# A change to a kernel

A Trainium2 kernel in Tile. Each change is traced through the code before it is run; then its result is given, and at the end why.

## The inputs

From the reference program:

~~~python
D_MODEL = 1024
BATCH = 1
SEQ = 512
DEPTH = 1
GRID_W = 64
CTX_LEN = 256
N_HEADS = 8
HEAD_DIM = 128
D_GDN = N_HEADS * HEAD_DIM
CONV_K = 5
GDN_CHUNK = 64
SGU_GROUPS = 8
SGU_GROUP_DIM = 128
D_SGU = SGU_GROUPS * SGU_GROUP_DIM
SGU_CHUNK = 128
ROWS_PER_CHUNK = SGU_CHUNK // GRID_W
N_EXPERT_GROUPS = 4
EXPERTS_PER_GROUP = 8
N_EXPERTS = N_EXPERT_GROUPS * EXPERTS_PER_GROUP
TOP_K = 2
D_EXPERT = 256
N_MOD = 6
EPS = 1e-6
COL_BETA = 3 * D_GDN
COL_A = COL_BETA + 2 * N_HEADS
COL_Z = COL_A + 2 * N_HEADS
COL_U = COL_Z + D_GDN
COL_V = COL_U + D_SGU
COL_GATE = COL_V + D_SGU
D_IN = COL_GATE + 2 * D_MODEL
kernel_name = 'hybrid_gdn_sgu_hmoe_dit_block'
~~~

The reference program's inputs, by name, type and shape:

~~~text
x: float32 [1, 512, 1024]
c: float32 [1, 1024]
ctx: float32 [1, 256, 1024]
c_ctx: float32 [1024]
ada_w: float32 [1, 1024, 6144]
ada_b: float32 [1, 6144]
norm_mix_g: float32 [1, 1024]
w_in: float32 [1, 1024, 8224]
conv_w: float32 [1, 5, 3072]
a_log: float32 [1, 2, 8]
dt_bias: float32 [1, 2, 8]
gdn_norm_g: float32 [1, 128]
sgu_ln_g: float32 [1, 1024]
sgu_ln_b: float32 [1, 1024]
sgu_w: float32 [1, 8, 128, 128]
sgu_b: float32 [1, 8, 128]
w_branch_a: float32 [1, 1024, 1024]
w_branch_b: float32 [1, 1024, 1024]
w_out: float32 [1, 1024, 1024]
norm_ffn_g: float32 [1, 1024]
router_group_w: float32 [1, 1024, 4]
router_group_b: float32 [1, 4]
router_expert_w: float32 [1, 1024, 32]
router_expert_b: float32 [1, 32]
expert_w1: float32 [1, 32, 1024, 256]
expert_w3: float32 [1, 32, 1024, 256]
expert_w2: float32 [1, 32, 256, 1024]
final_norm_g: float32 [1024]
~~~

## The kernel

This version passes the check below. Parts that the changes do not touch are left out, as marked.

~~~python
from contextlib import ExitStack
import numpy as np
import concourse.bass as bass
import concourse.tile as tile
from concourse import bass_utils, mybir
from concourse import bacc as _bacc
from concourse._compat import with_exitstack
F32 = mybir.dt.float32
F32R = mybir.dt.float32r
I32 = mybir.dt.int32
U32 = mybir.dt.uint32
AF = mybir.ActivationFunctionType
ALU = mybir.AluOpType
PSUM = bass.MemoryType.PSUM
DRAM = bass.MemoryType.DRAM
MUL, ADD, SUB = ALU.mult, ALU.add, ALU.subtract
D = 1024
KT = 8
T = 512
TC = 256
H = 8
NP = 4
NCC, NLC = 2, 4
NCH = NCC + NLC
NM, NML = 2 * NCH, 2 * NLC
CAP = 128
NS, NB, NW = 5, 15, 5
NR = 32 - NS
NL = NR - NB
BASE = CAP * (NS + NB)
YROWS = BASE + 64 * NL
EPS = 1e-6
TZ, TU, TV, TG = 24, 32, 40, 48
def bc(ap, axis, n):
    shape = list(ap.shape)
    idx = [slice(None)] * len(shape)
    idx.insert(axis, None)
    shape.insert(axis, n)
    return ap[tuple(idx)].to_broadcast(shape)
class K:
    def __init__(self, ctx, tc, I, O):
        self.ctx, self.tc, self.nc, self.I, self.O = ctx, tc, tc.nc, I, O
        self.q = 0
        self.chain, self.cpos, self.pace_of = [], 0, 4
    def pool(self, name, bufs=1, space=None, es=None):
        kw = {} if space is None else {"space": space}
        return (es or self.ctx).enter_context(self.tc.tile_pool(name=name, bufs=bufs, **kw))
    def mm3(self, ps, wh, wl, xh, xl, kts=KT, first=True, last=True):
        mm = lambda *a, **k: self.pace(self.nc.tensor.matmul(*a, **k))
        for kt in range(kts):
            mm(ps, wh(kt), xh(kt), start=first and kt == 0, stop=False)
            mm(ps, wh(kt), xl(kt), start=False, stop=False)
            mm(ps, wl(kt), xh(kt), start=False, stop=last and kt == kts - 1)
    ER, ER2, EY, HB = 8, 8, 4, 2
    PIECES, XL = ((0, 32), (32, 48), (48, 64), (64, 96), (96, 128)), (3,)
    PACE, LAG, LEAD = (4, 4, 4, 4), 2, (180, 120, 60, 60)
    def after(self, op, first):
        self.tc.add_manual_dep(op.ins, first.ins.name, mybir.DependencyInfo(mybir.DependencyClass.NoSync, mybir.DependencyReason.DATA),
                               reason="order")
    def pace(self, mm):
        g = int(self.cpos // self.pace_of) - self.LAG
        self.cpos += 1
        if 0 <= g < len(self.chain):
            self.tc.add_manual_dep(mm.ins, self.chain[g].name,
                                   mybir.DependencyInfo(mybir.DependencyClass.NoSync, mybir.DependencyReason.DATA),
                                   reason="scan first")
        return mm
    def consts(self):
        nc, I = self.nc, self.I
        c, k = self.c, self.k
        self.ident = c.tile([128, 128], F32, name="ident")
# ... lines 72 to 74 left out
        self.ones = c.tile([128, 128], F32, name="ones")
        nc.gpsimd.memset(self.ones, 1.0)
        self.mup = c.tile([128, 128], F32, name="mup")
        nc.gpsimd.affine_select(out=self.mup, in_=self.ones, compare_op=ALU.is_ge, fill=0.0, base=0,
                                pattern=[[1, 128]], channel_multiplier=-1)
        self.mdn = c.tile([128, 128], F32, name="mdn")
        nc.gpsimd.affine_select(out=self.mdn, in_=self.ones, compare_op=ALU.is_ge, fill=0.0, base=0,
                                pattern=[[-1, 128]], channel_multiplier=1)
        self.eps = c.tile([128, 1], F32, name="eps")
# ... lines 84 to 87 left out
    def ld(self, name, shape, pool, eng):
        t = pool.tile(shape, F32, name=name)
        eng.dma_start(t, self.I[name])
        return t
    def split(self, hi, lo, src, lo_eng=None):
        nc = self.nc
        a = nc.scalar.copy(hi, src)
        b = (lo_eng or nc.vector).tensor_tensor(lo, src, hi.bitcast(F32), op=SUB)
        return a, b
    def ada_piece(self, r, kt, k, ps, pool, tag, bufs):
        nc = self.nc
        w = pool.tile([128, 2, 512], F32, tag=tag, bufs=bufs, name="adaw")
        (nc.gpsimd if r == 0 and k == 0 else nc.sync).dma_start(w, self.I["adaw"][r, kt, k])
        for g in range(2 * k, 2 * k + 2):
            nc.tensor.matmul(ps[32 * g:32 * g + 32], self.cc_s[:, kt, :], w[:, g % 2, :],
                             start=kt == 0, stop=kt == KT - 1, tile_position=(0, 32 * g))
    def ada_end(self, r, ps, pool):
        nc = self.nc
        sb = pool.tile([128, 512], F32, tag="stage", bufs=2, name="ada_sb")
        self.ada_op = nc.scalar.copy(sb, ps)
        pt = self.ps.tile([128, 4, 128], F32, tag="wx", bufs=2, name="ada_pt")
# ... lines 109 to 111 left out
        m = self.c.tile([128, nr, 16], F32, name=f"mod{r}")
# ... lines 113 to 117 left out
    def ada_rest(self):
        for r in (1, 2):
            ps = self.psc.tile([128, 512], F32, tag="wc", name="ada_ps")
            for kt in range(KT):
                for k in range(2):
                    self.ada_piece(r, kt, k, ps, self.wp, "raw", 3)
                    if kt == KT - 1 and k == 1:
                        self.mods[r] = self.ada_end(r, ps, self.wp)
                    yield
    def rms_rows(self, xt, n, pool, pfx):
        nc = self.nc
        ps = self.ps.tile([128, 512], F32, tag="ms", bufs=2, name=pfx + "ss")
        acc = pool.tile([128, n], F32, name=pfx + "sum")
        for kt in range(KT):
            sq = acc if kt == 0 else pool.tile([128, n], F32, tag=pfx + "sq", bufs=3, name=pfx + "sq")
# ... lines 133 to 136 left out
        r = pool.tile([128, n], F32, tag=pfx + "rstd", name=pfx + "rstd")
# ... lines 138 to 140 left out
    def modulate(self, kt, xt, sc, sh, hi, lo, n, pool, pfx, dve, lo_eng):
        nc = self.nc
        h = pool.tile([128, n], F32, tag=pfx + "mh", bufs=2, name=pfx + "mh")
        if dve:
            nc.vector.tensor_scalar(h, xt[:, kt, :], sc[:, kt:kt + 1], sh[:, kt:kt + 1], op0=MUL, op1=ADD)
        else:
            nc.scalar.activation(h, xt[:, kt, :], AF.Identity, scale=sc[:, kt:kt + 1], bias=sh[:, kt:kt + 1])
        return self.split(hi[:, kt, :], lo[:, kt, :], h, lo_eng)
    def start(self):
        nc, I, c = self.nc, self.I, self.c
        es = ExitStack()
        sp = self.pool("start", es=es)
        xt = sp.tile([128, KT, T], F32, name="xt")
        ct = sp.tile([128, KT, TC], F32, name="ct")
# ... lines 155 to 158 left out
        self.cc_s = c.tile([128, KT, 32], F32, name="cc_s")
        nc.scalar.activation(self.cc_s, self.cc, AF.Silu)
        ps = self.ps.tile([128, 512], F32, tag="wx", bufs=2, name="ada_ps0")
# ... lines 162 to 176 left out
        for k in range(2):
            s = c.tile([128, KT], F32, name=f"sc{k}")
# ... lines 179 to 187 left out
    def wtile(self, src, n=128):
        nc = self.nc
        t = lambda tag, dt, bufs: self.wp.tile([128, KT, 128], dt, tag=tag, bufs=bufs, name=tag)[:, :, :n]
        raw, wh, wl = t("raw", F32, 3), t("wh", F32R, 2), t("wl", F32R, 2)
        nc.sync.dma_start(raw, src)
        self.q += 1
        ops = self.split(wh, wl, raw, nc.gpsimd if self.q % 3 == 0 else nc.vector)
        if self.q <= 2:
            for op, first in zip(ops, self.first[self.q - 1]):
                self.after(op, first)
        return (lambda kt: wh[:, kt, :]), (lambda kt: wl[:, kt, :])
    def proj_x(self, w, ps, hi=None, lo=None):
        hi = self.xhi if hi is None else hi
        lo = self.xlo if lo is None else lo
        self.mm3(ps, w[0], w[1], lambda kt: hi[:, kt, :], lambda kt: lo[:, kt, :])
    def proj_c(self, w, ps):
        self.mm3(ps, w[0], w[1], lambda kt: self.chi[:, kt, :], lambda kt: self.clo[:, kt, :])
    def gates(self):
        nc, c = self.nc, self.c
        es = ExitStack()
        gp = self.pool("gates", es=es)
        w = self.wtile(self.I["wba"], 48)
        px = self.ps.tile([128, 512], F32, tag="wx", bufs=2, name="ba_x")
        pc = self.psc.tile([128, 256], F32, tag="wc", name="ba_c")
        self.proj_c(w, pc[0:48])
        self.proj_x(w, px[0:48])
        raw = gp.tile([48, TC + T], F32, name="ba_raw")
        nc.scalar.copy(raw[:, :TC], pc[0:48])
        nc.scalar.copy(raw[:, TC:], px[0:48])
        pt = self.ps.tile([128, NCH, 32], F32, tag="ms", bufs=2, name="ba_t")
# ... lines 218 to 221 left out
        a = gp.tile([128, 8, NCH, 2], F32, name="a")
        nc.vector.tensor_tensor(by_n(a), cols(0), bc(self.dtb, 1, NCH), op=ADD)
        beta = c.tile([128, 8, NCH, 2], F32, name="beta")
        nc.scalar.activation(by_n(beta), cols(1), AF.Sigmoid)
        self.beta = beta
        W = NCH * 16
        fl = lambda t: t.rearrange("p x n h -> p (x n h)")
        ab = gp.tile([128, W], F32, name="ab")
        nc.scalar.activation(ab, fl(a), AF.Abs)
        e = gp.tile([128, W], F32, name="e")
        nc.scalar.activation(e, ab, AF.Exp, scale=-1.0)
        z = gp.tile([128, W], F32, name="z")
# ... lines 234 to 236 left out
        z2 = gp.tile([128, W], F32, name="z2")
        nc.vector.tensor_tensor(z2, z, z, op=MUL)
        q = gp.tile([128, W], F32, name="qp")
# ... lines 240 to 244 left out
        sp = gp.tile([128, 8, NCH, 2], F32, name="sp")
        nc.vector.scalar_tensor_tensor(fl(sp), q, 2.0, ab, op0=MUL, op1=ADD)
        na = c.tile([128, 8, 2], F32, name="na")
        nc.scalar.activation(na, self.alog, AF.Exp)
        nc.vector.tensor_scalar(na, na, -1.0, None, op0=MUL)
        g = gp.tile([128, 8, NCH, 2], F32, name="g")
        nc.vector.tensor_tensor(g, sp, bc(na, 2, NCH), op=MUL)
        M = NP * NM
        gg = g.rearrange("p x n h -> p (x n h)")
        pg = self.ps.tile([128, 2, M], F32, tag="ms", bufs=2, name="pg")
        pl = self.ps.tile([128, 2 * M], F32, tag="ms", bufs=2, name="pl")
# ... lines 256 to 258 left out
        tile = lambda pool, name: pool.tile([128, 2, NP, NM], F32, name=name)
# ... lines 260 to 267 left out
        dl = gp.tile([128, 2, M], F32, name="dl")
# ... lines 269 to 274 left out
        self.rowsd = self.dp.tile([2, 2, M, 128], F32, name="rowsd")
        for i, t in enumerate((Gf, flat(eG))):
            pr = self.ps.tile([M, 2, 128], F32, tag="ms", bufs=2, name="pr")
            for k in range(2):
                nc.tensor.transpose(pr[:, k, :], t[:, k], self.ident)
            rs = gp.tile([M, 2, 128], F32, tag="rs", bufs=2, name="rs")
# ... lines 281 to 283 left out
    def rows(self, i, k, q, m0):
        return bc(self.rowsd[i, k, NM * q + m0:NM * q + NM].rearrange("m t -> (m t)"), 0, 128)
    def conv(self, ps, n, ct, out, eng=None):
        nc = self.nc
        eng = eng or nc.vector
        acc = self.cp.tile([128, 512], F32, tag="acc", bufs=2, name="acc")
        w = lambda d: self.convw[:, ct, d:d + 1]
        nc.scalar.activation(acc[:, :n], ps[:, :n], AF.Copy, scale=w(2))
        for d in (0, 1, 3, 4):
            o = d - 2
            lo, hi = max(0, -o), n - max(0, o)
            eng.scalar_tensor_tensor(acc[:, lo:hi], ps[:, lo + o:hi + o], w(d), acc[:, lo:hi], op0=MUL, op1=ADD)
        nc.scalar.activation(out, acc[:, :n].rearrange("p (n t) -> p n t", t=128), AF.Silu)
    def pair_front(self, q):
        nc, P, O, F = self.nc, self.hq[q % 2], self.hp, self.fp
        kT = P.tile([128, NM, 128], F32, tag="kT", name="kT")
        vt = P.tile([128, NM, 128], F32, tag="vt", name="vt")
        qT = F.tile([128, NML, 128], F32, tag="qT", name="qT")
        by_head = lambda t: t.rearrange("p (n h) t -> p n h t", h=2)
        gr = F.tile([128, 2, NM, 128], F32, tag="gr", name="gr")
# ... lines 304 to 307 left out
        E = gr[:, 1]
        nc.vector.tensor_tensor(E, gr[:, 0], gr[:, 1], op=ALU.min)
        nc.scalar.activation(E, E, AF.Exp)
        for kind, base in (("k", 8), ("v", 16), ("q", 0)):
            t = by_head({"k": kT, "q": qT, "v": vt}[kind])
            for h in range(2):
                ct = base + 2 * q + h
                w = self.wtile(self.I["win"][ct])
                if kind != "q":
                    pc = self.psc.tile([128, 256], F32, tag="wc", name="pc")
                    self.proj_c(w, pc)
                px = self.ps.tile([128, 512], F32, tag="wx", bufs=2, name="px")
# ... lines 320 to 328 left out
            if kind == "v":
                for g in range(0, NM, 4):
                    pt = self.ps.tile([128, 4, 128], F32, tag="ms", bufs=2, name="ptv")
# ... lines 332 to 335 left out
        ktok = O.tile([128, NM, 128], F32, tag="ktok", name="ktok")
        for g in range(0, NM, 4):
            pt = self.ps.tile([128, 4, 128], F32, tag="ms", bufs=2, name="pt")
# ... lines 339 to 341 left out
        qd = O.tile([128, 2, NML, 128], F32, tag="qd", name="qd")
# ... lines 343 to 345 left out
        sq = O.tile([128, 2, NML, 128], F32, tag="S", name="sq")
        nc.scalar.activation(sq[:, 0], qT, AF.Square)
        ps = self.ps.tile([128, NML], F32, tag="ms", bufs=2, name="pss")
        for j in range(NML):
            nc.tensor.matmul(ps[:, j:j + 1], sq[:, 0, j, :], self.ones[:, 0:1], start=True, stop=True)
        cq = P.tile([128, NML], F32, tag="cq", name="cq")
        nc.vector.tensor_scalar(cq, ps, EPS, 128.0 * EPS, op0=ADD, op1=MUL)
        S = O.tile([128, 2, NML, 128], F32, tag="S", name="S")
        for g in range(0, NML, 4):
            pq = self.ps.tile([128, 4, 128], F32, tag="ms", bufs=2, name="pq")
# ... lines 356 to 361 left out
    def k_side(self, P, q, kT, gr, E):
        nc = self.nc
        ss = P.tile([128, NM], F32, tag="ssk", name="ssk")
        for g in range(0, NM, 4):
            pt = self.ps.tile([128, 4, 128], F32, tag="ms", bufs=2, name="pks")
# ... lines 367 to 370 left out
        n1 = P.tile([128, NM], F32, tag="n1", name="n1")
# ... lines 372 to 374 left out
        cf = P.tile([128, 3, 2, NM], F32, tag="cf", name="cf")
# ... lines 376 to 380 left out
        L = gr[:, 0]
# ... lines 382 to 384 left out
        for g in range(0, NM, 4):
            pk = self.ps.tile([128, 4, 128], F32, tag="ms", bufs=2, name="pk")
# ... lines 387 to 391 left out
    def subst(self, L):
        nc = self.nc
        ld = self.dp.tile([128, NM, 128], F32, tag="Ld", bufs=2, name="Ld")
        nc.sync.dma_start(ld, L)
        X = self.xp.tile([112, 32, 32], F32, tag="X", name="X")
        XT = self.xp.tile([112, 32, 32], F32, tag="XT", name="XT")
# ... lines 398 to 408 left out
        for j in range(1, 31):
            m = 31 - j
            tmp = self.xp.tile([112, 384], F32, tag="xtmp", bufs=1, name="xtmp")
# ... lines 412 to 415 left out
        XT = self.xp.tile([112, 32, 32], F32, tag="XT", name="XT2")
        nc.scalar.copy(XT, X.rearrange("p r c -> p c r"))
        td = self.dp.tile([2, 112, 32, 32], F32, tag="Td", bufs=2, name="Td")
# ... lines 419 to 421 left out
    def inverse(self, q, L, td):
        nc = self.nc
        U = self.Tm[q % 2]
        A = self.xp.tile([128, NM, 32], F32, tag="A", name="A")
        AT = self.xp.tile([128, NM, 64], F32, tag="XT", name="AT")
# ... lines 427 to 441 left out
        pq = self.ps.tile([128, NM, 32], F32, tag="ms", bufs=2, name="pqt")
# ... lines 443 to 448 left out
        Q = self.xp.tile([128, NM, 32], F32, tag="xtmp", bufs=1, name="Q")
        nc.scalar.copy(Q, pq)
        pu = self.ps.tile([128, NM, 32], F32, tag="ms", bufs=2, name="pun")
# ... lines 452 to 457 left out
        put = self.ps.tile([128, NM, 32], F32, tag="ms", bufs=2, name="put")
# ... lines 459 to 470 left out
        Q = self.xp.tile([128, NM, 64], F32, tag="X", name="Q64")
        for n0, nn in ((0, 8), (8, 4)):
            pq = self.ps.tile([128, 8, 64], F32, tag="ms", bufs=2, name="pqh")
# ... lines 474 to 479 left out
        for n0, nn in ((0, 8), (8, 4)):
            pu = self.ps.tile([128, 8, 64], F32, tag="ms", bufs=2, name="puh")
# ... lines 482 to 490 left out
    def scan_step(self, c, step, d):
# ... lines 492 to 500 left out
        pc = self.psc.tile([128, 2, 2, 128], F32, tag=f"ch{d}", bufs=1, name="pch")
        pk, pv = pc[:, 0], pc[:, 1]
        if st is None:
            R = c["vtok"][:, ms[0]:ms[1] + 1]
        else:
            if not last:
                dec = P.tile([128, 2, 128], F32, tag=f"dec{d}", name="dec")
# ... lines 508 to 511 left out
            R = P.tile([128, 2, 128], F32, tag=f"R{d}", name="R")
# ... lines 513 to 518 left out
        if not last:
            vd = P.tile([128, 2, 128], F32, tag=f"vd{d}", name="vd")
# ... lines 521 to 525 left out
            ns = P.tile([128, 2, 128], F32, tag=f"st{d}", bufs=2, name="ns")
# ... lines 527 to 530 left out
        if lat:
            j = n - NCC
            vn = P.tile([128, 2, 128], F32, tag=f"vn{d}", name="vn")
            for h, m in enumerate(ms):
                nc.scalar.activation(vn[:, h], pv[:, h], AF.Copy, scale=c["cf"][:, 0, d, m:m + 1])
            if d == 0:
                c["po"], c["end"] = self.psc.tile([128, 2, 2, 128], F32, tag="po", name="po"), None
# ... lines 538 to 551 left out
    def pair_scans(self, c):
        c["o"] = self.hp.tile([128, NML, 128], F32, tag="o", name="o")
        self.chain, self.cpos, self.pace_of = [], -self.LEAD[c["q"]], self.PACE[c["q"]]
        for step in range(NCH):
            for ab in zip(*(self.scan_step(c, step, d) for d in range(2))):
                self.chain += ab
        self.pair_out(c)
    def pair_out(self, c):
        nc, P, q = self.nc, self.hp, c["q"]
        o = c["o"]
        zs = P.tile([128, NLC, 2, 128], F32, tag="S", name="zs")
        for h in range(2):
            nc.sync.dma_start(zs[:, :, h, :], self.zd[q][:, h].rearrange("p (n t) -> p n t", t=128))
        r = P.tile([128, NML], F32, tag="orr", name="orr")
        for g in range(2):
            sq = self.psc.tile([128, 4, 128], F32, tag="po", name="osq")
# ... lines 568 to 575 left out
        for g in range(2):
            pt = self.psc.tile([128, 4, 128], F32, tag="po", name="pyt")
# ... lines 578 to 581 left out
        d = self.dp.tile([128, 2, T], F32, name=f"yd{q}")
# ... lines 583 to 585 left out
    def fill(self, n=1):
        for _ in range(n):
            if self.fills:
                self.fills.pop(0)()
    def col_tile(self, tile_i, dst, func, scale=1.0):
        nc = self.nc
        w = self.wtile(self.I["win"][tile_i])
        px = self.ps.tile([128, 512], F32, tag="wx", bufs=2, name="pcol")
        self.proj_x(w, px)
        t = self.wp.tile([128, 512], F32, tag="stage", bufs=2, name="stage")
# ... lines 596 to 602 left out
    def col_z(self, q, h):
        if q not in self.zd:
            self.zd[q] = self.dp.tile([128, 2, T], F32, name=f"zd{q}")
        self.col_tile(TZ + 2 * q + h, self.zd[q][:, h], AF.Silu)
    def col_gate(self, j):
        self.col_tile(TG + j, self.gd[j], AF.Tanh, 0.5)
    def sgu(self, bp, mp):
        nc, I = self.nc, self.I
        hi = bp.tile([128, 8, T], F32R, name="bhi")
        lo = bp.tile([128, 8, T], F32R, name="blo")
        v = mp.tile([128, 8, 4, 128], F32, name="v")
        wsT = mp.tile([128, 8, 128], F32, name="wsT")
        nc.scalar.dma_start(wsT, I["wst"])
        t2 = mp.tile([128, 8, 128], F32, name="t2")
        nc.scalar.dma_start(t2, bc(I["bs"], 0, 128))
        lng = mp.tile([128, 8], F32, name="lng")
        nc.scalar.dma_start(lng, I["lng"])
        lnb = mp.tile([128, 8], F32, name="lnb")
        nc.scalar.dma_start(lnb, I["lnb"])
        ada = self.ada_rest()
        st = mp.tile([128, 4, 8, 6], F32, name="bst")
        for j in range(8):
            next(ada), next(ada)
            t = self.col_tile(TV + j, None, AF.Gelu_apprx_tanh)
            pt = self.ps.tile([128, 4, 128], F32, tag="wx", bufs=2, name="pvt")
# ... lines 628 to 632 left out
        for g in range(2):
            pr = self.ps.tile([128, 4, 128], F32, tag="ms", bufs=2, name="prs")
# ... lines 635 to 638 left out
        mv = mp.tile([128, 4, 2], F32, name="mv")
        for n in range(4):
            nc.vector.bn_aggr(mv[:, n, :], st[:, n])
        rs = mp.tile([128, 4], F32, name="mrs")
# ... lines 643 to 646 left out
        for g in range(8):
            next(ada), next(ada)
            u = self.col_tile(TU + g, None, AF.Gelu_apprx_tanh)
            pm = self.ps.tile([128, 4, 128], F32, tag="ms", bufs=2, name="pmx")
            for n in range(4):
                nc.tensor.matmul(pm[:, n, :], v[:, g, n, :], wsT[:, g, :], start=True, stop=True)
            t = mp.tile([128, 512], F32, tag="mx", bufs=1, name="mx")
# ... lines 654 to 658 left out
    def load_split(self, srcs, pool):
        nc = self.nc
        hi = pool.tile([128, 8, T], F32R, name="bhi")
        lo = pool.tile([128, 8, T], F32R, name="blo")
        for k, src in enumerate(srcs):
            y = pool.tile([128, T], F32, tag="yl", bufs=2, name="yl")
            nc.scalar.dma_start(y, src)
            self.split(hi[:, k], lo[:, k], y)
        return hi, lo
    def branch(self, j, gate, wsrc, hi, lo, pool):
        nc = self.nc
        sg = pool.tile([128, 512], F32, tag="gv", bufs=2, name="sg")
        nc.sync.dma_start(sg, self.gd[gate])
        w = self.wtile(wsrc)
        pb = self.ps.tile([128, 512], F32, tag="wx", bufs=2, name="pbr")
        self.proj_x(w, pb, hi, lo)
        nc.vector.scalar_tensor_tensor(sg, sg, 1.0, pb, op0=ADD, op1=MUL)
        return sg
    def col_row(self, name, col, pool, rpool=None):
        nc = self.nc
        pt = self.ps.tile([8, 128], F32, tag="ms", bufs=2, name="pcr")
        nc.tensor.transpose(pt, col, self.ident)
        sb = pool.tile([8, 128], F32, tag="crs", bufs=2, name="crs")
        nc.scalar.copy(sb, pt)
        d = self.dp.tile([8, 128], F32, name=name + "d")
        nc.sync.dma_start(d, sb)
        row = (rpool or pool).tile([128, D], F32, name=name)
        nc.sync.dma_start(row, bc(d.rearrange("k p -> (k p)"), 0, 128))
        return row
    def load_wo(self, pool):
        nc = self.nc
        self.wo = []
        for kt in range(KT):
            raw = self.wp.tile([128, D], F32, tag="raw", bufs=3, name="woraw")
            nc.sync.dma_start(raw, self.I["wo"][128 * kt:128 * kt + 128])
            wh = pool.tile([128, D], F32R, name=f"woh{kt}")
            wl = pool.tile([128, D], F32R, name=f"wol{kt}")
            self.split(wh, wl, raw, nc.gpsimd if kt % 3 == 0 else nc.vector)
            self.wo.append((wh, wl))
    def tail_rows(self, pool):
        nc, I = self.nc, self.I
        hm = pool.tile([128, 8], F32, name="hm")
# ... lines 701 to 703 left out
        sc = pool.tile([128, 8], F32, name="sc4")
        nc.vector.scalar_tensor_tensor(sc, self.mods[2][:, 0, 0:8], 1.0, self.gffn, op0=ADD, op1=MUL)
        self.m4 = self.col_row("m4r", sc, pool)
        wr = pool.tile([128, KT, 36], F32, name="wr")
        nc.scalar.dma_start(wr, I["wr"])
        br = pool.tile([128, 36], F32, name="br")
        nc.scalar.dma_start(br, bc(I["br"], 0, 128))
        w3 = pool.tile([128, KT, 36], F32, name="w3")
        nc.gpsimd.tensor_tensor(w3, wr, bc(self.mods[1][:, 0, 8:16], 2, 36), op=MUL)
        nc.gpsimd.tensor_tensor(wr, wr, bc(sc, 2, 36), op=MUL)
        pl = self.ps.tile([128, 36], F32, tag="ms", bufs=2, name="plc")
# ... lines 715 to 718 left out
    def tail_mix(self, RM, R3):
        nc, I, c = self.nc, self.I, self.c
        es = ExitStack()
# ... lines 722 to 726 left out
        lg = self.ep.tile([128, 4, 36], F32, name="lg")
        self.route_tiles()
        h2d = self.dp.tile([T, D], F32, name="h2d")
        def load(n):
            x = op.tile([128, D], F32, tag="x1", bufs=3, name="x1")
            nc.sync.dma_start(x, I["x"][128 * n:128 * n + 128])
            return x
        xs = [load(n) for n in range(3)]
        self.load_parts(self.ER)
        for n in range(4):
            x1 = xs[n] if n < 3 else load(n)
            for h in range(2):
                po = (psq if n % 2 else self.ps).tile([128, 512], F32, tag="wx", bufs=2, name="pwo")
# ... lines 740 to 746 left out
            xT = op.tile([128, KT, 128], F32, tag="xT", bufs=1, name="xT")
            for g in range(2):
                pt = self.ps.tile([128, 4, 128], F32, tag="ms", bufs=2, name="pht")
# ... lines 750 to 756 left out
            pl = self.ps.tile([128, 36], F32, tag="ms", bufs=2, name="plg")
            for kt in range(KT):
                nc.tensor.matmul(pl, xT[:, kt, :], wr[:, kt, :], start=kt == 0, stop=kt == KT - 1)
            ss = op.tile([128, 2], F32, tag="ss2", bufs=2, name="ss2")
            sq = psq.tile([128, D], F32, tag="sq", bufs=1, name="sqx")
# ... lines 762 to 774 left out
        self.xst = self.xs.tile([128, KT, 2 * T + 64], F32, name="xst")
        R3.close()
        nc.gpsimd.memset(self.xst[:, :, 2 * T:], 0.0)
        self.load_parts(self.ER + self.ER2 - 4)
        self.route(lg)
    def route_tiles(self):
        nc, ep = self.nc, self.ep
        self.iot = lambda t, pat, base=0: nc.gpsimd.iota(t, pattern=pat, base=base, channel_multiplier=0,
                                                         allow_small_or_imprecise_dtypes=True)
        self.w8 = ep.tile([128, 8], F32, name="w8")
        self.iot(self.w8, [[-1, 8]], 8)
        self.we = ep.tile([128, 32], F32, name="we")
        self.iot(self.we, [[-1, 32]], 40)
        self.thr = ep.tile([128, 9], F32, name="thr")
        self.iot(self.thr, [[128, 9]])
        self.thrr = ep.tile([128, NR], F32, name="thrr")
        self.iot(self.thrr, [[1, NR]])
        self.ids = ep.tile([128, NR], F32, name="ids")
        self.iot(self.ids, [[1, NR]], NS)
        self.row = ep.tile([128, 128], F32, name="row")
        self.iot(self.row, [[1, 128]])
    def first_max(self, p, w, tag, out=None):
        nc, rp = self.nc, self.ep
        n = p.shape[-1]
        mx = rp.tile([128, 4], F32, name=tag + "m")
        nc.vector.tensor_reduce(mx, p, axis=mybir.AxisListType.X, op=ALU.max)
        eq = rp.tile([128, 4, n], F32, name=tag + "e")
        nc.vector.tensor_tensor(eq, p, bc(mx, 2, n), op=ALU.is_equal)
        nc.vector.tensor_tensor(eq, eq, bc(w, 1, 4), op=MUL)
        if out is None:
            out = rp.tile([128, 4], F32, name=tag + "i")
        nc.vector.tensor_reduce(out, eq, axis=mybir.AxisListType.X, op=ALU.max)
        return mx, out, eq
    def route(self, lg):
        nc, c = self.nc, self.c
        es = ExitStack()
# ... lines 811 to 813 left out
        X = mybir.AxisListType.X
        BF = mybir.dt.bfloat16
# ... lines 816 to 820 left out
        t4 = ap.tile([128, 4, 4, 8], F32, name="t4")
        nc.vector.tensor_tensor(t4, le, bc(geq, 3, 8), op=MUL)
        li = ap.tile([128, 4, 8], F32, name="li")
        nc.vector.tensor_reduce(li, t4.rearrange("p n g e -> p n e g"), axis=X, op=ADD)
        ei = ap.tile([128, 2, 4], F32, name="ei")
# ... lines 826 to 828 left out
        l2, _, _ = self.first_max(li, w8, "b", ei[:, 1])
        nc.vector.scalar_tensor_tensor(ei, bc(gi, 1, 2), 8.0, ei, op0=MUL, op1=ADD)
        e8 = ei.rearrange("p k n -> p (k n)")
        OH = ap.tile([128, 8, 32], BF, name="OH")
        nc.vector.tensor_tensor(OH, bc(we, 1, 8), bc(e8, 2, 32), op=ALU.is_equal)
        LT = ap.tile([128, 8, 32], BF, name="LT")
        nc.vector.tensor_tensor(LT, bc(e8, 2, 32), bc(we, 1, 8), op=ALU.is_gt)
        pr = self.ps.tile([128, 4, 32], F32, tag="ms", bufs=2, name="prk")
# ... lines 837 to 841 left out
        slot = rp.tile([128, 2, 4, 32], F32, name="slot")
        nc.vector.tensor_tensor(slot, OH.rearrange("p (k n) e -> p k n e", k=2), bc(pr, 1, 2), op=MUL)
        pos = rp.tile([128, 2, 4], F32, name="pos")
        nc.vector.tensor_reduce(pos, slot, axis=X, op=ADD)
        pc = self.ps.tile([128, 2, 32], F32, tag="ms", bufs=2, name="pct")
# ... lines 847 to 852 left out
        ge = rp.tile([128, 8, 9], F32, name="ge")
        nc.vector.tensor_tensor(ge, bc(p8, 2, 9), bc(thr, 1, 8), op=ALU.is_ge)
        r8 = rp.tile([128, 8], F32, name="r8")
        nc.vector.tensor_reduce(r8, ge[:, :, 1:8], axis=X, op=ADD)
        nc.vector.scalar_tensor_tensor(r8, r8, -128.0, p8, op0=MUL, op1=ADD)
        ohr = rp.tile([128, 8, 128], BF, name="ohr")
        for i in range(0, 8, 4):
            nc.vector.tensor_tensor(ohr[:, i:i + 4], bc(row, 1, 4), bc(r8[:, i:i + 4], 2, 128), op=ALU.is_equal)
        ohj = rp.tile([128, 8, 8], F32, name="ohj")
        nc.gpsimd.tensor_tensor(ohj, ge[:, :, 0:8], ge[:, :, 1:9], op=SUB)
        jt = rp.tile([128, 2, 8, 8], BF, name="jt")
        for o in range(2):
            nc.gpsimd.tensor_tensor(jt[:, o], ohj, bc(self.tokn[:, o], 2, 8), op=MUL)
        ptk = self.ps.tile([128, 2, 8], F32, tag="ms", bufs=2, name="ptk")
        for i in range(8):
            nc.tensor.matmul(ptk, ohr[:, i, :], jt[:, :, i, :], start=i == 0, stop=i == 7)
        tkf = rp.tile([128, 8], F32, name="tkf")
# ... lines 870 to 872 left out
        win = rp.tile([128, 32], F32, name="win")
        self.after(nc.vector.tensor_scalar(win, self.off, 2.0 * T - 64, None, op0=ALU.min), self.last)
        nc.vector.tensor_copy(self.offi, win[0:1])
        eg = rp.tile([128, 4, 4], F32, name="eg")
        self.after(nc.vector.tensor_tensor(eg, gl, bc(gm, 2, 4), op=SUB), self.last)
        nc.scalar.activation(eg, eg, AF.Exp)
        pg = rp.tile([128, 4], F32, name="pg_")
        nc.vector.tensor_reduce(pg, eg, axis=X, op=ADD)
        e2 = rp.tile([128, 4], F32, name="e2")
        self.after(nc.vector.tensor_tensor(e2, l2, l1, op=SUB), self.last)
# ... lines 883 to 886 left out
        kk = rp.tile([128, NR], F32, name="kk")
        self.after(nc.vector.scalar_tensor_tensor(kk, self.count[:, NS:], 32.0, we[:, NS:], op0=MUL, op1=ADD), self.last)
        rel = rp.tile([128, NR, NR], BF, name="rel")
        nc.vector.tensor_tensor(rel, bc(kk, 1, NR), bc(kk, 2, NR), op=ALU.is_gt)
        rank = rp.tile([128, NR], F32, name="rank")
        nc.vector.tensor_reduce(rank, rel, axis=X, op=ADD)
        nc.vector.tensor_tensor(rel[0:1], bc(self.thrr[0:1], 2, NR), bc(rank[0:1], 1, NR), op=ALU.is_equal)
        trr = rp.tile([1, NR, NR], F32, name="trr")
        def by_rank(i, t):
            nc.vector.tensor_tensor(trr, rel[0:1], bc(t, 1, NR), op=MUL)
            by = rp.tile([1, NR], F32, tag="by", name="by")
            nc.vector.tensor_reduce(by, trr, axis=X, op=ADD)
            nc.vector.tensor_copy(self.byi[i], by)
        by_rank(0, self.ids[0:1])
        for j in range(8):
            if j % 2 == 0:
                two = self.eraw_tile("xg", True).rearrange("p (k d) -> p k d", k=2)
            xg = two[:, j % 2]
            gather = nc.gpsimd.indirect_dma_start(out=xg, out_offset=None, in_=self.h2d,
                                                  in_offset=bass.IndirectOffsetOnAxis(ap=tki[:, j:j + 1], axis=0))
            pt = self.psm.tile([128, 8, 128], F32, tag="p2", bufs=2, name="pxt")
            for k in range(KT):
                nc.tensor.transpose(pt[:, k, :], xg[:, 128 * k:128 * k + 128], self.ident)
            nc.scalar.copy(self.xst[:, 0:4, 128 * j:128 * j + 128], pt[:, 0:4])
            nc.vector.tensor_copy(self.xst[:, 4:8, 128 * j:128 * j + 128], pt[:, 4:8])
        end = rp.tile([1, 32], F32, name="end")
# ... lines 913 to 915 left out
        mx = rp.tile([1, NS - 1], F32, name="mxe")
        nc.vector.tensor_tensor(mx, end[:, 0:NS - 1], end[:, 1:NS], op=ALU.max)
        nc.vector.tensor_copy(self.mxi[:, 0:NS - 1], mx)
        by_rank(1, win[0:1, NS:])
        by_rank(2, end[:, NS:])
        de = rp.tile([128, 32], F32, name="de")
        iot(de, [[CAP, 32]])
        ce = rp.tile([128, 32], F32, name="ce")
        nc.vector.tensor_scalar(ce[:, NS:], rank, float(NB), None, op0=ALU.min)
        nc.vector.tensor_tensor(ce[:, NS:], ce[:, NS:], rank, op=ADD)
        nc.vector.tensor_scalar(de[:, NS:], ce[:, NS:], 64.0, float(CAP * NS), op0=MUL, op1=ADD)
        nc.vector.tensor_scalar(ce, de, float(CAP), None, op0=ADD)
        self.after(nc.gpsimd.tensor_tensor(de, de, win, op=SUB), gather)
        dl = rp.tile([128, 2, 8], F32, name="dl")
# ... lines 930 to 933 left out
        yrow = rp.tile([128, 8], F32, name="yrow")
        nc.vector.tensor_tensor(yrow, p8, dl[:, 0], op=ADD)
        past = rp.tile([128, 8], F32, name="past")
# ... lines 937 to 942 left out
    def moe_setup(self):
        nc, c = self.nc, self.c
        BF = mybir.dt.bfloat16
        self.onesb = c.tile([128, 128], BF, name="onesb")
        nc.gpsimd.memset(self.onesb, 1.0)
        self.lt = c.tile([128, 128], BF, name="lt")
        nc.gpsimd.affine_select(out=self.lt, in_=self.onesb, compare_op=ALU.is_gt, fill=0.0, base=0,
                                pattern=[[1, 128]], channel_multiplier=-1)
        self.tokn = c.tile([128, 2, 8], F32, name="tokn")
        for o, (pat, m) in enumerate((([[0, 8]], 1), ([[0, 2], [128, 4]], 0))):
            nc.gpsimd.iota(self.tokn[:, o], pattern=pat, base=0, channel_multiplier=m, allow_small_or_imprecise_dtypes=True)
        self.gate = c.tile([128, 2, 4], F32, name="gate")
        self.count = c.tile([128, 32], F32, name="count")
        self.off = c.tile([128, 32], F32, name="off")
        self.offi = c.tile([1, 32], I32, name="offi")
        self.cnti = c.tile([1, 32], I32, name="cnti")
        self.mxi = c.tile([1, NS - 1], I32, name="mxi")
        self.byi = [c.tile([1, NR], I32, name=f"byi{i}") for i in range(3)]
        self.posi = c.tile([128, 8], I32, name="posi")
        self.tki = c.tile([128, 8], I32, name="tki")
        self.ysort = self.dp.tile([YROWS + 2 * T, D], F32, name="ysort")
    def define_rows(self):
        nc = self.nc
        v = self.ysort[:BASE].rearrange("(e s r) d -> s r e d", s=4, r=32)
        u = self.ysort[BASE:YROWS].rearrange("(e s r) d -> s r e d", s=2, r=32)
        w = self.ysort[YROWS:].rearrange("(e r) d -> e r d", r=128)
        src = self.I["wo"][0:128]
        src4 = src.rearrange("(r e) d -> r e d", e=4)
        return [lambda b=b, e=e: nc.sync.dma_start(v[b, :, e:min(e + 4, NS + NB)], src4[:, :min(4, NS + NB - e)]) for b in range(1, 4) for e in range(0, NS + NB, 4)] + \
            [lambda e=e: nc.sync.dma_start(u[1, :, e:min(e + 4, NL)], src4[:, :min(4, NL - e)]) for e in range(0, NL, 4)] + \
            [lambda e=e: nc.sync.dma_start(w[e], src) for e in range(2 * T // 128)]
    def eraw_tile(self, name, second=None):
        if second is None:
            i, self.nraw = self.nraw, self.nraw + 1
            second = self.er2 and (i < self.ER + self.ER2 or i % (self.ER + self.ER2) >= self.ER) and i >= self.ER
        if second:
            return self.er2.tile([128, 2048], F32, tag="eraw2", bufs=self.ER2, name=name)
        return self.er.tile([128, 2048], F32, tag="eraw", bufs=self.ER, name=name)
    def units(self):
        big = [(NS + r,) for r in range(NW)]
        small = [(NS + r, NS + r + 1) for r in range(NW, NR, 2)]
        self.U = [(0,)] + [(e, e + 1) for e in range(1, NS, 2)]
        while big or small:
            self.U += big[:1] + small[:2]
            big, small = big[1:], small[2:]
        ins = lambda u: [(e, k) for e in self.U[u] for k in range(2)]
        outs = lambda u: [(e, 2) for e in self.U[u]]
        self.LOADS = ins(0)
        for u in range(1, len(self.U)):
            self.LOADS += ins(u) + outs(u - 1)
        self.LOADS += outs(len(self.U) - 1)
        self.LOADS.sort(key=lambda p: p[0] >= NS)
    def load_parts(self, n):
        nc = self.nc
        while self.loaded < min(n, 96):
            e, k = self.LOADS[self.loaded]
            r = self.eraw_tile("eraw")
            if e < NS:
                nc.sync.dma_start(r, self.I["we"][e, k])
            else:
                if e not in self.eid:
                    self.eid[e] = nc.values_load(self.byi[0][0:1, e - NS:e - NS + 1], engines=(mybir.EngineType.SP,),
                                                 min_val=NS, max_val=31, skip_runtime_bounds_check_because="an expert")
                nc.sync.dma_start(r, self.I["we"][bass.ds(self.eid[e], 1), k].rearrange("o p f -> (o p) f"))
            self.eraw[e, k] = r
            self.loaded += 1
    def window(self, es, past=0):
        nc = self.nc
        n = 128 // len(es)
        xw = self.eh.tile([128, KT, 128], F32, tag="exw", bufs=2, name="exw")
        for i, e in enumerate(es):
            src = self.offi[0:1, e:e + 1] if e < NS else self.byi[1][0:1, e - NS:e - NS + 1]
            o = nc.values_load(src, engines=(mybir.EngineType.DVE,), min_val=0, max_val=2 * T - 64,
                               skip_runtime_bounds_check_because="the windows lie inside the tile")
            nc.vector.tensor_copy(xw[:, :, n * i:n * i + n], self.xst[:, :, bass.ds(o + past, n)])
        return xw
    def unit_in(self, es, w, xw):
        nc, ew = self.nc, self.ew
        n = 128 // len(es)
        p13 = self.ps.tile([128, 512], F32, tag="wx", bufs=2, name="p13")
        for kt in range(KT):
            for i in range(len(es)):
                r = slice(n * i, n * i + n)
                kw = {} if n == 128 else dict(tile_position=(0, n * i))
                nc.tensor.matmul(p13[r], xw[:, kt, r], w[i][kt // 4][:, kt % 4, :], start=kt == 0, stop=kt == KT - 1, **kw)
        hid = ew.tile([128, 256], F32, tag="hid", bufs=1, name="hid")
        nc.scalar.activation(hid, p13[:, 0:256], AF.Silu)
        nc.vector.tensor_tensor(hid, hid, p13[:, 256:512], op=MUL)
        pt = self.ps.tile([128, 2, 128], F32, tag="ms", bufs=2, name="pht2")
        for j in range(2):
            nc.tensor.transpose(pt[:, j, :], hid[:, 128 * j:128 * j + 128], self.ident)
        hT = ew.tile([128, 2, 128], F32, tag="hT", bufs=self.HB, name="hT")
        nc.vector.tensor_copy(hT, pt)
        return hT
    def rows_of(self, e):
        return self.nc.values_load(self.cnti[0:1, e:e + 1] if e < NS else self.byi[2][0:1, e - NS:e - NS + 1],
                                   engines=(mybir.EngineType.Pool,), min_val=0, max_val=2 * T,
                                   skip_runtime_bounds_check_because="an expert has at most T tokens")
    def unit_out(self, es, w2, hT, past=0):
        nc, ew = self.nc, self.ew
        n = 128 // len(es)
        p2 = self.psm.tile([128, 2, 512], F32, tag="p2", bufs=2, name="p2")
        for h in range(2):
            for kt in range(2):
                for i in range(len(es)):
                    r = slice(n * i, n * i + n)
                    kw = {} if n == 128 else dict(tile_position=(0, n * i))
                    nc.tensor.matmul(p2[r, h, :], hT[:, kt, r], w2[i][:, kt, 512 * h:512 * h + 512],
                                     start=kt == 0, stop=kt == 1, **kw)
        y = ew.tile([128, D], F32, tag="ey", bufs=self.EY, name="ey")
        nc.vector.tensor_tensor(y, p2.rearrange("p a b -> p (a b)"), self.m5, op=MUL)
        for i, e in enumerate(es):
            m = self.rows_of(e)
            row = CAP * e if e < NS + NB else BASE + 64 * (e - NS - NB)
            for a, b in self.PIECES:
                if past <= a < past + n:
                    kw = dict(cond=m > a) if a else {}
                    nc.gpsimd.dma_start(self.ysort[row + a:row + b], y[n * i + a - past:n * i + b - past], **kw)
    def second(self, es, w, w2):
        src = self.mxi[0:1, es[0]:es[0] + 1] if es[0] < NS else self.byi[2][0:1, es[0] - NS:es[0] - NS + 1]
        m = self.nc.values_load(src, min_val=0, max_val=2 * T, skip_runtime_bounds_check_because="an expert has at most T tokens")
        with self.tc.If(m > 64):
            self.unit_out(es, w2, self.unit_in(es, w, self.window(es, 64)), 64)
    def experts(self):
        done, cur, xw = 0, None, self.xst[:, :, 0:128]
        for u in range(len(self.U) + 1):
            self.load_parts(done + self.ER + self.ER2)
            last, cur = cur, None
            if u < len(self.U):
                es = self.U[u]
                w = [[self.eraw.pop((e, k)).rearrange("p (k c) -> p k c", k=4) for k in range(2)] for e in es]
                cur = es, w, self.unit_in(es, w, xw)
                if u + 1 < len(self.U):
                    xw = self.window(self.U[u + 1])
                done += 2 if len(es) == 1 else 0
            if last:
                es, w, hT = last
                w2 = [self.eraw.pop((e, 2)).rearrange("p (k c) -> p k c", k=2) for e in es]
                self.unit_out(es, w2, hT)
                done += 1 if len(es) == 1 else 6
                if len(es) == 2 and es[0] < NS + NB:
                    self.second(es, w, w2)
    def overflow(self):
        nc, tc, ew = self.nc, self.tc, self.ew
        mx = ew.tile([1, 1], I32, name="mx")
        nc.vector.tensor_reduce(mx, self.count[0:1, :], axis=mybir.AxisListType.X, op=ALU.max)
        v = nc.values_load(mx, min_val=0, max_val=T, skip_runtime_bounds_check_because="an expert has at most T tokens")
        with tc.If(v > 128):
            pidx = ew.tile([128, 1], F32, name="pidx")
            nc.gpsimd.iota(pidx, pattern=[[0, 1]], base=0, channel_multiplier=1, allow_small_or_imprecise_dtypes=True)
            dst = ew.tile([128, 3, 32], I32, name="dst")
            tkd = self.dp.tile([2 * T + 3 * 128 + 128, 1], I32, name="tkd")
            zt = ew.tile([128, 4], I32, name="zt")
            nc.vector.memset(zt, 0)
            nc.sync.dma_start(tkd[2 * T:].rearrange("(j p) o -> p (j o)", p=128), zt)
            nc.sync.dma_start(tkd[:2 * T].rearrange("(j p) o -> p (j o)", p=128), self.tki)
            for w in range(3):
                a = ew.tile([128, 32], F32, tag="ova", name="ova")
                nc.vector.tensor_scalar(a, self.count, pidx, -128.0 * (w + 1), op0=SUB, op1=ADD)
                nc.vector.tensor_scalar(a, a, 0.0, 1048576.0, op0=ALU.is_le, op1=MUL)
                nc.vector.tensor_tensor(a, a, self.off, op=ADD)
                nc.vector.tensor_scalar(a, a, pidx, 128.0 * (w + 1) + YROWS, op0=ADD, op1=ADD)
                nc.vector.tensor_copy(dst[:, w, :], a)
            cnt = ew.tile([1, 32], I32, name="cnt")
            nc.vector.tensor_copy(cnt, self.count[0:1, :])
            with tc.For_i(0, 32, 1) as e:
                v = nc.values_load(cnt[0:1, bass.ds(e, 1)], min_val=0, max_val=T,
                                   skip_runtime_bounds_check_because="an expert has at most T tokens")
                for w in range(3):
                    with tc.If(v > 128 * (w + 1)):
                        self.expert_dyn(e, w, dst, tkd)
    def expert_dyn(self, e, w, dst, tkd):
        nc, ew = self.nc, self.ew
        ET = mybir.EngineType
        o = nc.values_load(self.offi[0:1, bass.ds(e, 1)], engines=(ET.SP,), min_val=0, max_val=2 * T,
                           skip_runtime_bounds_check_because="a count of the 2 T assignments")
        di = ew.tile([128, 1], I32, tag="di", name="di")
        nc.vector.tensor_copy(di, dst[:, w, bass.ds(e, 1)])
        si = ew.tile([128, 1], I32, tag="dsi", name="dsi")
# ... lines 1122 to 1127 left out
        xg = ew.tile([128, D], F32, tag="ey", bufs=self.EY, name="dxg")
# ... lines 1129 to 1131 left out
        xT, hT = buf[:, 0:KT], buf[:, KT:KT + 2]
        for k in range(KT):
            pt = self.ps.tile([128, 128], F32, tag="ms", bufs=2, name="dpt")
            nc.tensor.transpose(pt, xg[:, 128 * k:128 * k + 128], self.ident)
            nc.vector.tensor_copy(xT[:, k, :], pt)
        p13 = self.ps.tile([128, 512], F32, tag="wx", bufs=2, name="dp13")
# ... lines 1138 to 1140 left out
        hid = ew.tile([128, 256], F32, tag="hid", bufs=1, name="dhid")
        nc.scalar.activation(hid, p13[:, 0:256], AF.Silu)
        nc.vector.tensor_tensor(hid, hid, p13[:, 256:512], op=MUL)
        for k in range(2):
            pt = self.ps.tile([128, 128], F32, tag="ms", bufs=2, name="dpt2")
            nc.tensor.transpose(pt, hid[:, 128 * k:128 * k + 128], self.ident)
            nc.vector.tensor_copy(hT[:, k, :], pt)
        y = ew.tile([128, D], F32, tag="ey", bufs=self.EY, name="dy")
        for h in range(2):
            p2 = self.ps.tile([128, 512], F32, tag="wx", bufs=2, name="dp2")
# ... lines 1151 to 1156 left out
    def combine_load(self):
        nc, I = self.nc, self.I
        row = self.xst.rearrange("p k t -> p (k t)")
        self.xs4 = [row[:, D * n:D * n + D] for n in range(4)]
        self.gr = row[:, 4 * D:5 * D]
        self.res_load([n for n in range(5) if n not in self.XL])
    def res_load(self, ns, first=None):
        for n in ns:
            i = self.nc.sync.dma_start(*((self.xs4[n], self.x1d[128 * n:128 * n + 128]) if n < 4 else (self.gr, bc(self.I["fg"], 0, 128))))
            if first:
                self.after(i, first)
    def combine(self):
        nc, ew = self.nc, self.ew
        gr, xs = self.gr, self.xs4
        for n in range(4):
# ... lines 1172 to 1180 left out
            ss = ew.tile([128, 2], F32, tag="fss", bufs=2, name="fss")
# ... lines 1182 to 1192 left out
    def run(self):
# ... lines 1194 to 1204 left out
        self.xhi = self.hx.tile([128, KT, T], F32R, name="xhi")
        self.xlo = self.hx.tile([128, KT, T], F32R, name="xlo")
        with right():
            hc = self.pool("hc", es=R1)
        self.chi = hc.tile([128, KT, TC], F32R, name="chi")
        self.clo = hc.tile([128, KT, TC], F32R, name="clo")
# ... lines 1211 to 1222 left out
        self.Tm = [self.hq[k].tile([128, 2, NM, 128], F32, name=f"Tm{k}") for k in range(2)]
# ... lines 1224 to 1226 left out
        self.gd = self.dp.tile([16, 128, T], F32, name="gd")
# ... lines 1228 to 1239 left out
        es = ExitStack()
# ... lines 1241 to 1244 left out
        md = self.dp.tile([8, 128, T], F32, name="md")
# ... lines 1246 to 1251 left out
        RM = ExitStack()
# ... lines 1253 to 1255 left out
        self.mhi = rm.tile([128, 8, T], F32R, name="mhi")
        self.mlo = rm.tile([128, 8, T], F32R, name="mlo")
# ... lines 1258 to 1260 left out
        for j in range(8):
            t = self.branch(j, j, self.I["wa"][j], yhi, ylo, yp)
            b = yp.tile([128, T], F32, tag="mb", bufs=2, name="mb")
# ... lines 1264 to 1270 left out
        self.x1d = self.dp.tile([T, D], F32, name="x1d")
        self.er = self.pool("er")
        self.eraw, self.parts, self.hids, self.loaded = {}, {}, {}, 0
# ... lines 1274 to 1276 left out
        self.ew = self.pool("ew")
# ... lines 1278 to 1281 left out
def pack(x, c, ctx, c_ctx, ada_w, ada_b, norm_mix_g, w_in, conv_w, a_log, dt_bias, gdn_norm_g,
# ... lines 1283 to 1285 left out
    A = lambda t: np.ascontiguousarray(np.asarray(t))
    cm = lambda t: A(np.asarray(t).T.reshape(KT, 128, -1).transpose(1, 0, 2))
    col = lambda v: A(np.asarray(v).reshape(-1, 128).T)
    tiles = lambda w: A(np.asarray(w).reshape(KT, 128, -1, 128).transpose(2, 1, 0, 3))
    w = np.asarray(w_in)[0]
    I = {}
# ... lines 1292 to 1324 left out
    w2 = np.asarray(expert_w2)[0].reshape(32, 2, 128, D).transpose(0, 2, 1, 3).reshape(32, 1, 128, 2048)
# ... lines 1326 to 1328 left out
def tile_block(ctx: ExitStack, tc: tile.TileContext, I, O):
    K(ctx, tc, I, O).run()
def kernel(**inputs):
    arrays = pack(**inputs)
    nc = _bacc.Bacc("TRN2", target_bir_lowering=False, num_devices=1)
    I = {k: nc.dram_tensor(k, v.shape, F32, kind="ExternalInput").ap() for k, v in arrays.items()}
    out = nc.dram_tensor("out", (T, D), F32, kind="ExternalOutput").ap()
    with tile.TileContext(nc, schedule_with_timeline_sim=True) as tc:
        tile_block(tc, I, {"out": out})
    r = bass_utils.run_bass_kernel_spmd(nc, [arrays], core_ids=[0])
    return np.asarray(r.results[0]["out"]).reshape(1, T, D)
~~~

## The check

Each version is built for the chip and then run in the instruction-level simulator with its race detector on. The run must end, and the outputs must be finite and agree with the reference within bounds. A version can fail by a data race, a semaphore race, a deadlock, NaN or inf, wrong values, a read of memory that it has not written, or a refusal by the build. The simulator fills memory that was never written with NaN and refuses most reads of bytes that still belong to an earlier tile. Tile gives a tile its slot at its first write; tiles of one tag take their slots in the order in which the code first writes them, while other ready work may be reordered; a deadlock over slots is found when the kernel is built.

## Change 1, to the kernel above

~~~diff
--- before.py
+++ after.py
@@ -51,7 +51,7 @@
             mm(ps, wh(kt), xh(kt), start=first and kt == 0, stop=False)
             mm(ps, wh(kt), xl(kt), start=False, stop=False)
             mm(ps, wl(kt), xh(kt), start=False, stop=last and kt == kts - 1)
-    ER, ER2, EY, HB = 8, 8, 4, 2
+    ER, ER2, EY, HB = 8, 8, 4, 3
     PIECES, XL = ((0, 32), (32, 48), (48, 64), (64, 96), (96, 128)), (3,)
     PACE, LAG, LEAD = (4, 4, 4, 4), 2, (180, 120, 60, 60)
     def after(self, op, first):
@@ -775,7 +775,7 @@
         self.xst = self.xs.tile([128, KT, 2 * T + 64], F32, name="xst")
         R3.close()
         nc.gpsimd.memset(self.xst[:, :, 2 * T:], 0.0)
-        self.load_parts(self.ER + self.ER2 - 4)
+        self.load_parts(13)
         self.route(lg)
     def route_tiles(self):
         nc, ep = self.nc, self.ep
@@ -898,10 +898,9 @@
             nc.vector.tensor_reduce(by, trr, axis=X, op=ADD)
             nc.vector.tensor_copy(self.byi[i], by)
         by_rank(0, self.ids[0:1])
+        two = [self.eraw_tile("xg", True).rearrange("p (k d) -> p k d", k=2) for _ in range(2)]
         for j in range(8):
-            if j % 2 == 0:
-                two = self.eraw_tile("xg", True).rearrange("p (k d) -> p k d", k=2)
-            xg = two[:, j % 2]
+            xg = two[j // 2 % 2][:, j % 2]
             gather = nc.gpsimd.indirect_dma_start(out=xg, out_offset=None, in_=self.h2d,
                                                   in_offset=bass.IndirectOffsetOnAxis(ap=tki[:, j:j + 1], axis=0))
             pt = self.psm.tile([128, 8, 128], F32, tag="p2", bufs=2, name="pxt")
@@ -991,7 +990,6 @@
         for u in range(1, len(self.U)):
             self.LOADS += ins(u) + outs(u - 1)
         self.LOADS += outs(len(self.U) - 1)
-        self.LOADS.sort(key=lambda p: p[0] >= NS)
     def load_parts(self, n):
         nc = self.nc
         while self.loaded < min(n, 96):
@@ -1058,9 +1056,10 @@
                 if past <= a < past + n:
                     kw = dict(cond=m > a) if a else {}
                     nc.gpsimd.dma_start(self.ysort[row + a:row + b], y[n * i + a - past:n * i + b - past], **kw)
-    def second(self, es, w, w2):
+    def second(self, es, w):
         src = self.mxi[0:1, es[0]:es[0] + 1] if es[0] < NS else self.byi[2][0:1, es[0] - NS:es[0] - NS + 1]
         m = self.nc.values_load(src, min_val=0, max_val=2 * T, skip_runtime_bounds_check_because="an expert has at most T tokens")
+        w2 = [self.eraw[e, 2].rearrange("p (k c) -> p k c", k=2) for e in es]
         with self.tc.If(m > 64):
             self.unit_out(es, w2, self.unit_in(es, w, self.window(es, 64)), 64)
     def experts(self):
@@ -1074,14 +1073,14 @@
                 cur = es, w, self.unit_in(es, w, xw)
                 if u + 1 < len(self.U):
                     xw = self.window(self.U[u + 1])
-                done += 2 if len(es) == 1 else 0
+                if len(es) == 2 and es[0] < NS + NB:
+                    self.second(es, w)
+                done += 2 * len(es)
             if last:
                 es, w, hT = last
                 w2 = [self.eraw.pop((e, 2)).rearrange("p (k c) -> p k c", k=2) for e in es]
                 self.unit_out(es, w2, hT)
-                done += 1 if len(es) == 1 else 6
-                if len(es) == 2 and es[0] < NS + NB:
-                    self.second(es, w, w2)
+                done += len(es)
     def overflow(self):
         nc, tc, ew = self.nc, self.tc, self.ew
         mx = ew.tile([1, 1], I32, name="mx")
~~~

### Trace

1. Hunks in diff order.
 - `HB` goes from 2 to 3: tag `hT` in pool `ew`, [128,2,128] F32, 1024 B more per partition.
 - `load_parts(self.ER + self.ER2 - 4)`, which is 12, becomes `load_parts(13)`: one more `eraw2` tile before `route`.
 - `route`: four `xg` tiles, made every second `j`, become two, indexed `two[j // 2 % 2][:, j % 2]`, in tag `eraw2`.
 - `units`: the sort of `LOADS` is removed, so load order and tile-to-slot mapping change.
 - `second` loses its `w2` parameter and reads `self.eraw[e, 2]`.
 - `experts`: `second` moves to just after `unit_in(u)` and `window(u+1)`; `done` adds `2 * len(es)` there and `len(es)` after `unit_out`.

2. Unit list. `big` is (5)..(9). `small` is (10,11)..(30,31), 11 pairs. U is (0), (1,2), (3,4), (5), (10,11), (12,13), (6), (14,15), (16,17), (7), (18,19), (20,21), (8), (22,23), (24,25), (9), (26,27), (28,29), (30,31): 19 units and 32 experts, so 96 loads, matching `min(n, 96)`.

3. Unsorted `LOADS`: 0-1 are (0,0),(0,1); 2-5 are the inputs of 1 and 2; 6 is (0,2); 7-10 are the inputs of 3 and 4; 11-12 are (1,2),(2,2); 13-14 are (5,0),(5,1); 15-16 are (3,2),(4,2); 17-20 are the inputs of 10 and 11; 21 is (5,2).
 Does the early call touch `byi[0]` before `by_rank(0, ...)` writes it? `load_parts(13)` loads indices 0..12, all with `e < NS`. The first `e >= NS` load is index 13, exactly one past. It is issued by `load_parts(0 + 16)` at u=0 of `experts`; `window` there needs the offsets that `route` writes, and the call itself sits in the omitted part of `run`. The limit of 13 fits the new order.

4. Pools of the loads. `eraw_tile` sends i 0..7 to `er`, 8..15 to `er2`, 16..23 to `er`, 24..31 to `er2`. The `xg` calls pass `True` and do not advance `nraw`. Before `route`, `eraw2` holds i=8..12, five tiles; two `xg` tiles make seven, and i=13 makes eight. Index 14 needs a release.
 Which release can serve it? The `xg` tiles: `two[0]` is last read by the transposes of j=5, `two[1]` by those of j=7, all inside `route`. Index 15 takes the second. Neither waits on expert work. A strict rotation would instead make index 14 wait for i=8, (3,1); the old code would then have had i=12 wait for (3,1), whose last reader `second` needed later loads 13 and 14, so it could not have built. Slots therefore come from whatever is free.

5. Later trips. Is every slot for a load freed by code that precedes it? Before trip u, `done` is the inputs of units below u plus the outputs of units below u-1, which is precisely the index where ins(u) starts. Values: u=0: 0; u=1: 2; u=2: 2+4+1=7; u=3: 7+4+2=13. Loads reach `done+15`. Any 16 consecutive indices contain 8 of each pool, so each pool has at most 8 tiles at or above `done`.
 Tiles below `done` must have only earlier readers. Inputs of v<u are read by `unit_in(v)` and by `second(v)`, now in trip v. Outputs of v<u-1 are read by `second(v)` in trip v and `unit_out(v)` in trip v+1, at most u-1. No load waits on later code.

6. `w2 = [self.eraw[e, 2]...]`: is the key present at trip u? The order is ins(u), outs(u-1), ins(u+1), outs(u), so outs(u) ends at `done` plus at most 4+2+4+2=12, below 16. u=1: indices 11,12, with loads through 17. u=2: 15,16, through 22. u=4, (10,11): done=13+2+2=17, outs(4) at 26,27, loads through 32. The `pop` is in trip u+1, after this read, so the key exists. On the last trip, u=19, `load_parts` is capped at 96 and outs(18) are loaded.

7. `hT` slots. At `second(u)` live tiles are `hT(u-1)`, still awaiting `unit_out(u-1)` later in the same trip, `hT(u)`, and the new one in the If: three. `HB = 3` holds them. `hT(u-2)` was consumed in trip u-1. With three buffers nothing inside the If waits on code after it.

8. Other tags in the moved If. `exw` has two buffers: `xw(u+1)` is live, `xw(u)` was finished by `unit_in(u)`, and the past-64 window takes that slot. u=1 and u=2 fit the same way. `hid` (1), `wx` (2), `ms` (2) and `p2` (2) have only short-lived users that precede the If or lie inside it. `ey` (4) is freed by earlier output DMAs. No slot closes a cycle.

9. Does moving `second` before `unit_out(u)` reorder writes to `ysort`? With n=64 and past=0 the pieces start at 0, 32, 48; with past=64 they start at 64 and 96. `row = CAP * e` gives 128 rows per expert for e<20, and `second` runs only for `es[0] < NS + NB`, the last pair being (18,19). Rows are disjoint, so order does not affect values. `y` offsets are 0..32 and 32..64 plus 64·i, in bounds. `mxi` is read at 1 and 3, inside its four cells; `byi[2]` is written by `by_rank(2, ...)` in `route`.

10. The reused `xg` tiles. j=0,1 use `two[0]`; j=2,3 `two[1]`; j=4,5 `two[0]`; j=6,7 `two[1]`. The gather of j=4 overwrites bytes read by the eight transposes of j=0. Is this ordered? Both go through the same tile, whose write-after-read dependence Tile tracks, so the Pool queue waits for TensorE. The Trainium skill says a semaphore wait on the issuing sequencer precedes DMA dispatch, which is where that wait sits.
 Could it loop? Transposes of j=0 need gather 0 and a `p2` slot; from j=2 on that slot is emptied by the ScalarE and VectorE copies of earlier j. `self.after(nc.gpsimd.tensor_tensor(de, ...), gather)` still names gather 7, and `de` comes later in code. The chain is acyclic. Each transpose reads only the half its gather filled.

11. Registers on SP. `eid[e]` remains in use from (e,0) to (e,2). Relative order of the `e >= NS` loads is unchanged by dropping a stable sort, so about four are live, as before. The condition value in `second` is short-lived.

12. Space: 1024 B growth. `er` and `er2` are 65536 B each, `xst` 8·1088·4=34816, `ey` 16384, `exw` 8192, `hid` 1024, `hT` 3072: 194560 B before constants and route tiles, whose lifetimes are partly in omitted lines of `run` and `tail_mix`. The total cannot be formed; a residual risk stays against about 208 KiB usable.

13. Weighing. No certain fault was found. The riskiest new access is the earlier read of `self.eraw[e, 2]` with its longer-held slots; `done += 2 * len(es)` and the 12-of-16 lookahead close it, and `HB = 3` closes the matching `hT` need. Remaining doubts are space and slot order in unseen lines. The forecast is that the version should pass.

Verdict before the run: it passes the check (chance of passing: 85 in 100).

### Result

The version passed the check. It also gave the right result on a Trainium2 chip.

## Why change 1 passed

A near version deadlocked:

~~~text
DeadlockException: Deadlock detected!
Tile eraw_8279 (needed by I-8280, InstDMACopy from kernel.py::1004) is waiting for a slot of tag 'eraw' (without tag= or offset=, a tile's tag is its name) of pool 'er' (bufs=8); all of that tag's slots are held by eraw_7423, eraw_7425, eraw_7427, eraw_7429, eraw_7431, eraw_7433, eraw_8160, eraw_8162.
Tile hT_8241 (needed by I-8208, BassTileConditionalBlock from kernel.py::1063) is waiting for a slot of tag 'hT' (without tag= or offset=, a tile's tag is its name) of pool 'ew' (bufs=2); all of that tag's slots are held by hT_8149, hT_8190.
[cut]
~~~

From that version to this one:

~~~diff
--- before.py
+++ after.py
@@ -52,5 +52,5 @@
             mm(ps, wh(kt), xl(kt), start=False, stop=False)
             mm(ps, wl(kt), xh(kt), start=False, stop=last and kt == kts - 1)
-    ER, ER2, EY, HB = 8, 8, 4, 2
+    ER, ER2, EY, HB = 8, 8, 4, 3
     PIECES, XL = ((0, 32), (32, 48), (48, 64), (64, 96), (96, 128)), (3,)
     PACE, LAG, LEAD = (4, 4, 4, 4), 2, (180, 120, 60, 60)
~~~

The easiest place to break is `hT`. `second(es, w)` now runs right after `unit_in(u)`, before `unit_out(u-1)`. At that point `hT(u-1)` still awaits its `unit_out`, `hT(u)` has just been made, and the `unit_in` inside the `If` makes one more: three live tiles. `HB = 3` gives three slots.

With `HB = 2` the message shows exactly this. `hT_8241`, needed by the `BassTileConditionalBlock`, waits while `hT_8149` and `hT_8190` hold both slots; likely these are `hT(u-1)` and `hT(u)`. `unit_out(u-1)` would free the first. It probably cannot overtake, because its `p2` tile comes after the `p2` tile of the `If` in code order within one tag. The message is cut, so that link is not shown. The waiting `eraw` load is likely downstream, its slots held by weights that blocked work still reads.

The deciding rule comes from the statement of slot order under "The check" and the message: a tile whose slots are all held by users stuck behind it is a build deadlock. Before the change `second` followed `unit_out(u)`, when only `hT(u+1)` and the new tile were live, so two slots sufficed. The loads hold because `done` equals the start of ins(u), and outs(u) ends within 12 of the 16 ahead.

The trace in hindsight. The forecast was right. Step 7 decided it: it counted three live `hT` tiles against `HB = 3`, the very tag of the near version's message, where two held tiles and one waiting tile make the three. Step 13 ranks the `eraw` read first and `hT` second, but names both closing lines. Recounted: 19 units, 96 loads, `done` of 0, 2, 7, 13, and 194560 B for the listed tiles all agree. Step 7 did not say why `unit_out(u-1)` could not run ahead. Steps 4 and 12 rested on left-out lines of `run` and `tail_mix`; the pass shows that space and slot order held in the build. The chip run also gave the right result.

To carry over. When a block that allocates a tile is moved ahead of the consumer that frees an older tile of the same tag, count the tiles live at the new place against `bufs`, including those made inside an `If`.
